# A change to a kernel

A Trainium2 kernel in Tile for eight cores. Each change is traced through the code before it is run; then its result is given, and at the end why.

## The inputs

From the reference program:

~~~python
D_MODEL = 1024
BATCH = 1
SEQ = 256
DEPTH = 2
CHUNK = 64
Q_BLOCK = 128
EPS = 1e-6
N_HEADS = 6
NOPE_DIM = 128
ROPE_DIM = 64
V_DIM = 128
Q_LORA = 384
KV_LORA = 256
ROPE_THETA = 10000.0
ATTN_WIDTH = N_HEADS * V_DIM
POOL_WINDOWS = (2, 4, 8, 16)
N_POOL_GROUPS = len(POOL_WINDOWS)
POOL_GROUP_DIM = 64
POOL_WIDTH = N_POOL_GROUPS * POOL_GROUP_DIM
MIX_WIDTH = ATTN_WIDTH + POOL_WIDTH
IN_COLS = Q_LORA + KV_LORA + ROPE_DIM + POOL_WIDTH
D_FF = 2816
N_EXPERTS = 8
TOP_K = 2
D_FF_EXPERT = 3584
N_DENSE = (DEPTH + 1) // 2
N_MOE = DEPTH // 2
kernel_name = "hybrid_mla_pool_moe_sandwich"
_drawn_inputs = setup_float32
def setup_float32(seed: int = 0) -> dict:
    key = jax.random.key(0)
    ks = iter(jax.random.split(key, 32))
    f32 = jnp.float32
    def w(shape, fan_in):
        return jax.random.normal(next(ks), shape, f32) * (fan_in ** -0.5)
    def gain(shape):
        return 1.0 + 0.05 * jax.random.normal(next(ks), shape, f32)
    return {
        "x": jax.random.normal(next(ks), (BATCH, SEQ, D_MODEL), f32),
        "attn_pre_g": gain((DEPTH, D_MODEL)),
        "attn_post_g": gain((DEPTH, D_MODEL)),
        "ffn_pre_g": gain((DEPTH, D_MODEL)),
        "ffn_post_g": gain((DEPTH, D_MODEL)),
        "w_in": w((DEPTH, D_MODEL, IN_COLS), D_MODEL),
        "q_norm_g": gain((DEPTH, Q_LORA)),
        "kv_norm_g": gain((DEPTH, KV_LORA)),
        "w_uq": w((DEPTH, Q_LORA, N_HEADS, NOPE_DIM + ROPE_DIM), Q_LORA),
        "w_ukv": w((DEPTH, KV_LORA, N_HEADS, NOPE_DIM + V_DIM), KV_LORA),
        "pool_w": w((DEPTH, N_POOL_GROUPS, POOL_GROUP_DIM, POOL_GROUP_DIM), POOL_GROUP_DIM),
        "pool_scale": gain((DEPTH, POOL_WIDTH)),
        "w_out": w((DEPTH, MIX_WIDTH, D_MODEL), MIX_WIDTH),
        "w_gate_d": w((N_DENSE, D_MODEL, D_FF), D_MODEL),
        "w_up_d": w((N_DENSE, D_MODEL, D_FF), D_MODEL),
        "w_down_d": w((N_DENSE, D_FF, D_MODEL), D_FF),
        "w_router": w((N_MOE, D_MODEL, N_EXPERTS), D_MODEL),
        "w_gate_e": w((N_MOE, N_EXPERTS, D_MODEL, D_FF_EXPERT), D_MODEL),
        "w_up_e": w((N_MOE, N_EXPERTS, D_MODEL, D_FF_EXPERT), D_MODEL),
        "w_down_e": w((N_MOE, N_EXPERTS, D_FF_EXPERT, D_MODEL), D_FF_EXPERT),
    }
def setup_float32(seed=0):
    import zlib
    import numpy as np
    out = dict(_drawn_inputs(seed))
    spreads = {}
    factors = {}
    for name, (base, spread) in spreads.items():
        noise = np.random.default_rng([zlib.crc32(name.encode()), seed]).standard_normal(out[name].shape)
        drawn = base * np.exp(spread * noise) if base else spread * noise
        out[name] = __import__('jax').numpy.asarray(drawn.astype(out[name].dtype))
    for name, factor in factors.items():
        out[name] = (out[name] * factor).astype(out[name].dtype)
    return out
def setup_inputs():
    return {k: jnp.asarray(v).astype(jnp.bfloat16) for k, v in setup_float32(0).items()}
~~~

## The kernel

This version passes the check below. Parts that the changes do not touch are left out, as marked.

~~~python
import contextlib
import numpy as np
import concourse.bass as bass
import concourse.tile as tile
from concourse import mybir
BF = mybir.dt.bfloat16
F32 = mybir.dt.float32
F16 = mybir.dt.float16
U32 = mybir.dt.uint32
AF = mybir.ActivationFunctionType
OP = mybir.AluOpType
AX = mybir.AxisListType
G8 = [list(range(8))]
C = 96
X = 128
B = dict(z0=1, a0=5, h0=1.5, f0a=0.5, f0=9.5, z1=9.5, a1=7)
W = dict(start=20, g0=9, tr=2, zo=3, z=22, sm=3, av=3, out0=8, out1=4, outf=13, sum=3, res0=4, res1=3, res2=15, h0=18, dn=3, rt=28, ps=4)
EPS = 1e-6
SCALE = 192.0 ** -0.5
NEG = -1.0e30
def input_shard_spec():
    c8 = ("core_a", "core_b", "hbm")
    return {
        "x": (None, c8, None),
        "w_out": (None, c8, None),
        "w_gate_d": (None, None, c8),
        "w_up_d": (None, None, c8),
        "w_down_d": (None, c8, None),
        "w_gate_e": (None, c8, None, None),
        "w_up_e": (None, c8, None, None),
        "w_down_e": (None, c8, None, None),
    }
def _tables():
    import ml_dtypes
    b16 = ml_dtypes.bfloat16
    p = np.arange(128)
    ident = np.eye(128, dtype=np.float32)
    z = np.zeros((128, 48), np.float32)
    z[p, 16 + p % 16] = 1.0
    tri = (p[:, None] < p[None, :]).astype(np.float32)
    cb = np.zeros((128, 624), np.float32)
    cb[:, 0:128] = ident
    cb[:, 128:176] = z
    cb[:, 176:304] = tri
    cb[0, 304:368] = 1.0
    cb[0, 432:496] = NEG
    for q in range(4):
        cb[q, 496 + 32 * q:528 + 32 * q] = 1.0
    qm = (p[:, None] % 32 == p[None, :] % 32).astype(np.float32)
    inv = 1.0 / (10000.0 ** (np.arange(0, 64, 2, dtype=np.float32) / 64.0))
    ang = np.arange(256, dtype=np.float32)[None, :] * inv.astype(np.float32)[:, None]
    cos, sin = np.cos(ang), np.sin(ang)
    cosf = np.concatenate([cos, cos], 0)
    sinf = np.concatenate([-sin, sin], 0)
    cf = np.zeros((128, 512), np.float32)
    cf[:, 0:128] = qm
    cf[0:64, 128:384] = cosf * SCALE
    cf[64:128, 128:384] = sinf * SCALE
    cf[:, 384:512] = 1 + np.arange(128)[None, :]
    pf = np.zeros((8, 128, 76), np.float32)
    pa = np.zeros((8, 128, 768), np.float32)
    t = np.arange(256)
    for c in range(8):
        for h in (0, 64):
            pf[c, h:h + 64, 0:32] = cosf[:, 32 * c:32 * c + 32]
            pf[c, h:h + 64, 32:64] = sinf[:, 32 * c:32 * c + 32]
        pf[c, :, 64] = 1.0 if c < 6 else 0.0
        pf[c, :, 65] = 1.0 if c == 6 else 0.0
        pf[c, :, 66] = 1.0 if c == 7 else 0.0
        pf[c, :, 67 + c] = 1.0
        if c >= 6:
            for half in range(2):
                win = (2, 4, 8, 16)[(c - 6) * 2 + half]
                start = np.maximum(t + 1 - win, 0)
                cnt = (t + 1 - start).astype(np.float32)
                a = ((t[None, :] >= start[:, None]) & (t[None, :] <= t[:, None])) / cnt[:, None]
                a = (a - np.eye(256)).T
# ... lines 78 to 81 left out
def kernel(tc, ins, outs):
    nc = tc.nc
    E = mybir.EngineType
    with tc.manual_schedule(engines={E.PE, E.Activation, E.DVE, E.SP}):
        _body(tc, ins, outs)
def _body(tc, ins, outs):
    nc = tc.nc
    EN = mybir.EngineType
    out = outs[0]
    cb_np, cf_np, pf_np, pa_np = _tables()
    cb_d = nc.inline_tensor(cb_np, name="tab_cb")
    cf_d = nc.inline_tensor(cf_np, name="tab_cf")
    pf_d = nc.inline_tensor(pf_np, name="tab_pf")
    pa_d = nc.inline_tensor(pa_np, name="tab_pa")
    SYNC = mybir.DependencyInfo(mybir.DependencyClass.Sync, mybir.DependencyReason.DATA)
    def after(inst, ev):
        if ev is not None:
            tc.add_manual_dep(inst.ins, ev.ins.name, SYNC, reason="pace")
        return inst
    LNEXP, SILU = "natural_log_exp_and_others", "silu_and_others"
    st = contextlib.ExitStack()
    with st:
        P = st.enter_context(tc.sbuf_pool(name="pers", bufs=1))
        GA = st.enter_context(tc.sbuf_pool(name="wa", bufs=2))
        GB = st.enter_context(tc.sbuf_pool(name="wb", bufs=4))
        PS = st.enter_context(tc.psum_pool(name="ps", bufs=8))
        def bank(dt=F32):
            return PS.tile([128, 512 if dt == F32 else 1024], dt, tag="bank", name="bank")
        def ring(pool=None):
            return (pool or GA).tile([128, 12288], BF, tag="ring", name="ring")
        ones = P.tile([128, 128], BF, name="ones")
        nc.vector.memset(ones[:], 1.0)
        epst = P.tile([128, 1], F32, name="epst")
        nc.vector.memset(epst[:], EPS)
        ln32 = P.tile([128, 1], F32, name="ln32")
        nc.vector.memset(ln32[:], float(np.log(32.0)))
        fill = P.tile([128, 256], BF, name="fill")
        nc.vector.memset(fill[:], 0.0)
        def warm(n):
            if n > 0:
                sc = bank()
                for _ in range(n):
                    nc.tensor.matmul(sc[:, 0:256], ones[:], fill[:], start=True, stop=True)
        w_in_t = {}
        def load_w_in(l, ev=None):
            t = ring()
            v = t[:].rearrange("p (k c) -> p k c", k=8)
            src = ins["w_in"][l].rearrange("(k p) c -> p k c", p=128)
            for a, b in ((384, 704), (0, 384), (704, 960)):
                after(nc.sync.dma_start(out=v[:, :, a:b], in_=src[:, :, a:b]), ev)
            w_in_t[l] = v
        def rope_columns(v, ev=None):
            for r in range(2):
                after(nc.gpsimd.tensor_copy(out=v[:, :, 960 + 64 * r:1024 + 64 * r], in_=v[:, :, 640:704]), ev)
                after(nc.gpsimd.tensor_copy(out=v[:, :, 1088 + 64 * r:1120 + 64 * r], in_=v[:, :, 672:704]), ev)
                after(nc.gpsimd.tensor_copy(out=v[:, :, 1120 + 64 * r:1152 + 64 * r], in_=v[:, :, 640:672]), ev)
        xb = P.tile([128, 256], BF, name="xb")
        cb = P.tile([128, 624], BF, name="cb")
        cf = P.tile([128, 512], F32, name="cf")
        qmat = cf[:, 0:128]
        ctab = cf[:, 128:384]
        iota = cf[:, 384:512]
        ident = cb[:, 0:128]
        gnames = ("attn_pre_g", "attn_post_g", "ffn_pre_g", "ffn_post_g")
        grow = P.tile([4, 8, 256], BF, name="grow")
        t0 = ring()
        w0 = t0[:].rearrange("p (k c) -> p k c", k=8)
        w_in_t[0] = w0
        wsrc = ins["w_in"][0].rearrange("(k p) c -> p k c", p=128)
        nc.sync.dma_start(out=w0[:, :, 384:704], in_=wsrc[:, :, 384:704])
        for q in range(4):
            (nc.scalar if q % 2 == 0 else nc.sync).dma_start(out=xb[q * 32:q * 32 + 32],
                                                             in_=ins["x"][0][:, q * 256:q * 256 + 256])
        nc.scalar.dma_start(out=cf[:, 0:128], in_=cf_d[:, 0:128])
        nc.sync.dma_start(out=cb[:], in_=cb_d[:, :])
        for i, nm in enumerate(gnames):
            nc.gpsimd.dma_start(out=grow[:, 2 * i:2 * i + 2],
                                                           in_=ins[nm].rearrange("l (q j) -> q l j", q=4))
        nc.sync.dma_start(out=w0[:, :, 0:384], in_=wsrc[:, :, 0:384])
        nc.sync.dma_start(out=w0[:, :, 704:960], in_=wsrc[:, :, 704:960])
        nc.scalar.preload_act_table_set(LNEXP)
        pid = nc.sync.partition_id()
        head = nc.sync.snap(pid % 6)
        pf = P.tile([128, 76], F32, name="pf")
        nc.sync.dma_start(out=pf[:], in_=pf_d[bass.ds(pid, 1), :, :].rearrange("o p w -> p (o w)"))
        at = {}
        def load_qkv(l, ev=None):
            qg = P.tile([128, 5], BF, name=f"qg{l}")
            after(nc.sync.dma_start(out=qg[:, 0:3], in_=ins["q_norm_g"][l].rearrange("(k p) -> p k", p=128)), ev)
            after(nc.sync.dma_start(out=qg[:, 3:5], in_=ins["kv_norm_g"][l].rearrange("(k p) -> p k", p=128)), ev)
            qgf = P.tile([128, 5], F32, name=f"qgf{l}")
            wuq = P.tile([128, 3, 256], BF, tag="wuq", name=f"wuq{l}")
            after(nc.sync.dma_start(
                out=wuq[:, :, 0:192],
                in_=ins["w_uq"][l].rearrange("(k p) h d -> p k h d", p=128)[:, :, bass.ds(head, 1), :]
                .rearrange("p k o d -> p k (o d)")), ev)
            wkv = P.tile([128, 2, 256], BF, tag="wkv", name=f"wkv{l}")
            after(nc.sync.dma_start(
                out=wkv[:],
                in_=ins["w_ukv"][l].rearrange("(k p) h d -> p k h d", p=128)[:, :, bass.ds(head, 1), :]
                .rearrange("p k o d -> p k (o d)")), ev)
            at["qkv", l] = (wuq, wkv, qgf)
            at["qkv_raw", l] = qg
        def fold_gains(l):
            wuq, wkv, qgf = at["qkv", l]
            fuq = P.tile([128, 3, 256], F16, tag="fuq", name=f"fuq{l}")
            fkv = P.tile([128, 2, 256], F16, tag="fkv", name=f"fkv{l}")
            for k in range(3):
                nc.vector.tensor_scalar(out=fuq[:, k, 0:192], in0=wuq[:, k, 0:192], scalar1=qgf[:, k:k + 1],
                                        scalar2=None, op0=OP.mult)
            for k in range(2):
                nc.scalar.activation(out=fkv[:, k], in_=wkv[:, k], func=AF.Copy, scale=qgf[:, 3 + k:4 + k])
            nc.vector.tensor_copy(out=fuq[:, :, 192:224], in_=fuq[:, :, 160:192])
            nc.vector.tensor_copy(out=fuq[:, :, 224:256], in_=fuq[:, :, 128:160])
            pw, psc = at["pool_raw", l]
            wp = P.tile([128, 2, 128], F16, tag="wp", name=f"wp{l}")
            for ch in range(2):
                nc.vector.scalar_tensor_tensor(out=wp[:, ch], in0=pw[:, ch], scalar=pf[:, 65 + ch:66 + ch],
                                               in1=psc[:, ch * 128:ch * 128 + 128], op0=OP.mult, op1=OP.mult)
            return fuq, fkv, wp
        def load_pool(l, ev=None):
            pw = P.tile([128, 2, 128], BF, tag="pw", name=f"pw{l}")
            nc.gpsimd.memset(pw[:], 0.0)
            for h in range(2):
                after(nc.sync.dma_start(out=pw[h * 64:h * 64 + 64, :, h * 64:h * 64 + 64],
                                        in_=ins["pool_w"][l].rearrange("(c h) i d -> h i c d", h=2)[h]), ev)
            psc = P.tile([128, 256], BF, tag="psc", name=f"psc{l}")
            after(nc.sync.dma_start(out=psc[:], in_=ins["pool_scale"][l].partition_broadcast(128)), ev)
            at["pool_raw", l] = (pw, psc)
        def prepare(l, ev=None):
            rope_columns(w_in_t[l], ev)
            after(nc.gpsimd.tensor_copy(out=at["qkv", l][2][:], in_=at["qkv_raw", l][:]), ev)
        def load_rest(l, ev=None):
            wo = P.tile([128, 1024], BF, tag="wo", name=f"wo{l}")
            after(nc.sync.dma_start(out=wo[:], in_=ins["w_out"][l]), ev)
            at["rest", l] = wo
        load_qkv(0)
        load_pool(0)
        prepare(0)
        pa = P.tile([128, 768], F16, name="pa")
        def load_tables(ev):
            after(nc.sync.dma_start(out=cf[:, 128:512], in_=cf_d[:, 128:512]), ev)
            after(nc.sync.dma_start(out=pa[:], in_=pa_d[bass.ds(pid, 1), :, :].rearrange("o p w -> p (o w)")), ev)
        dense = ring()
        wgd = dense[:, 0:2816].rearrange("p (k f) -> p k f", k=8)
# ... lines 227 to 229 left out
        def q_dense(ev):
            after(nc.sync.dma_start(out=wgd, in_=ins["w_gate_d"][0].rearrange("(k p) f -> p k f", p=128)), ev)
            after(nc.sync.dma_start(out=wud, in_=ins["w_up_d"][0].rearrange("(k p) f -> p k f", p=128)), ev)
        def q_dense_down(ev):
            after(nc.sync.dma_start(out=wdd[:, 0:2], in_=ins["w_down_d"][0, 0:256].rearrange("(c p) d -> p c d", p=128)), ev)
            after(nc.sync.dma_start(out=wdd[0:96, 2], in_=ins["w_down_d"][0, 256:352]), ev)
        def moe_views(t):
            return (t[:, 0:4096].rearrange("p (k f) -> p k f", k=8),
                    t[:, 4096:8192].rearrange("p (k f) -> p k f", k=8),
                    t[:, 8192:12288].rearrange("p (c d) -> p c d", c=4))
# ... lines 240 to 242 left out
        def moe_piece(g, piece, part, ev):
            if piece == 0 and part != 1:
                groups.append(moe_views(ring(GB if g < 4 or g == 6 else GA)))
            a, b, d = groups[g]
            lo, hi = {None: (0, 2), 0: (0, 1), 1: (1, 2)}[part]
            if piece < 8:
                w, src = (a, wgs) if piece < 4 else (b, wus)
                if g < 6:
                    k, c = slice(piece % 4 * 2 + lo, piece % 4 * 2 + hi), slice(0, 512)
                else:
                    k = slice(piece % 2 * 4 + 2 * lo, piece % 2 * 4 + 2 * hi)
                    c = slice(piece % 4 // 2 * 256, piece % 4 // 2 * 256 + 256)
                after(nc.sync.dma_start(out=w[:, k, c], in_=src[:, k, g * 512 + c.start:g * 512 + c.stop]), ev)
            else:
                c = slice(512 * lo, 512 * hi)
                after(nc.sync.dma_start(out=d[:, piece - 8, c], in_=wds[:, g * 4 + piece - 8, c]), ev)
        moe_list = [(g, p, None) for g in range(7) for p in range(12)]
        def moe_burst(n, ev):
            while n > 0 and moe_list:
                g, p, part = moe_list.pop(0)
                if part is None and n < 1:
                    moe_list.insert(0, (g, p, 1))
                    part = 0
                n -= 1 if part is None else 0.5
                moe_piece(g, p, part, ev)
        zsend = P.tile([128, 8, 32], F16, name="zsend")
        vp = P.tile([128, 2, 2, 128], F16, name="vp")
        nc.gpsimd.memset(vp[:], 0.0)
        gbt = P.tile([128, 8, 256], BF, name="gbt")
        def gain(i, eng):
            gps = bank()
            nc.tensor.matmul(gps[:], cb[0:4, 496:624], grow[:, 2 * i:2 * i + 2].rearrange("p a b -> p (a b)"),
                             start=True, stop=True)
            o = gbt[:, 2 * i:2 * i + 2].rearrange("p a b -> p (a b)")
            if eng == 0:
                nc.vector.tensor_copy(out=o, in_=gps[:])
            else:
                nc.scalar.copy(out=o, in_=gps[:])
        gb = {(nm, l): gbt[:, 2 * i + l] for i, nm in enumerate(gnames) for l in range(2)}
        def coll(dst, src, **kw):
            with tc.collective(replica_groups=G8, shared_outs=[dst], sems=1) as cc:
                (r,) = cc.sems
                inc = cc.remote_dma_broadcast_einops(dst, src, remote_sem=r, **kw)
                cc.wait_inc(r, inc, acquire=[dst])
        def rsqrt_mean(o, tot):
            nc.scalar.activation(out=o, in_=tot, func=AF.Ln, scale=1.0 / 1024, bias=epst[:])
            nc.scalar.activation(out=o, in_=o, func=AF.Exp, scale=-0.5)
        def transposed(h):
            hT = P.tile([128, 2, 4, 32], F16, tag="hT", name="hT")
            pts = [bank(F16) for _ in range(2)]
            for jj in range(2):
                nc.tensor.transpose(pts[jj][:, 0:128], h[:, jj * 128:jj * 128 + 128], idh[:])
            warm(W["tr"])
            nc.scalar.copy(out=hT[:, 0].rearrange("p b c -> p (b c)"), in_=pts[0][:, 0:128])
            ev = nc.vector.tensor_copy(out=hT[:, 1].rearrange("p b c -> p (b c)"), in_=pts[1][:, 0:128])
            return hT, ev
        def jhalf(w, n):
            return w.rearrange("p (q n j) -> p n q j", n=2, q=4)[:, n]
# ... lines 301 to 314 left out
        def residual(recv, gpost, gpre, mid=None):
            pt = summed(recv)
            stat = P.tile([128, 2, 3], F32, tag="stat", name="stat")
            junk = P.tile([128, 256], BF, tag="junk", name="junk")
            junk2 = P.tile([128, 256], F32, tag="junk2", name="junk2")
            u = P.tile([128, 256], F32, tag="u", name="u")
            sp = bank()
            for n in range(2):
                s_ = slice(n * 128, n * 128 + 128)
                nc.vector.tensor_tensor(out=u[:, s_], in0=pt[n][:, 0:128], in1=gpost[:, s_], op=OP.mult)
                nc.scalar.activation(out=junk[:, s_], in_=pt[n][:, 0:128], func=AF.Square, accum_out=stat[:, n, 0:1])
                nc.vector.scalar_tensor_tensor(out=junk2[:, s_], in0=u[:, s_], scalar=2.0, in1=x[:, s_],
                                               op0=OP.mult, op1=OP.mult, accum_out=stat[:, n, 1:2])
                nc.vector.scalar_tensor_tensor(out=junk2[:, s_], in0=u[:, s_], scalar=1.0, in1=u[:, s_],
                                               op0=OP.mult, op1=OP.mult, accum_out=stat[:, n, 2:3])
                warm(W[f"res{n}"])
                nc.tensor.matmul(sp[:, 0:3], qmat, stat[:, n], start=(n == 0), stop=(n == 1))
            if mid is None:
                warm(W["res2"])
            if mid is not None:
                mid[0](u)
                mid[1]()
            r1 = P.tile([128, 1], F32, tag="r1", name="r1")
            ss = P.tile([128, 2], F32, tag="ss", name="ss")
            a = P.tile([128, 1], F32, tag="a", name="a")
            r2 = P.tile([128, 1], F32, tag="r2", name="r2")
            tot = P.tile([128, 1], F32, tag="tot", name="tot", bufs=2) if mid is None else None
            nc.scalar.activation(out=r1[:], in_=sp[:, 0:1], func=AF.Ln, scale=1.0 / 1024, bias=epst[:])
            nc.scalar.copy(out=ss[:], in_=sp[:, 1:3])
            nc.scalar.activation(out=r1[:], in_=r1[:], func=AF.Exp, scale=-0.5)
            nc.scalar.activation(out=a[:], in_=ss[:, 1:2], func=AF.Identity, scale=r1[:], bias=ss[:, 0:1])
            nc.scalar.activation(out=r2[:], in_=a[:], func=AF.Ln, scale=r1[:], bias=state["tot"][:])
            nc.scalar.activation(out=r2[:], in_=r2[:], func=AF.Exp, scale=-0.5, bias=ln32[:])
            nc.vector.scalar_tensor_tensor(out=x[:], in0=u[:], scalar=r1[:], in1=x[:], op0=OP.mult, op1=OP.add)
            if mid is not None:
                mid[2](r1)
            h = P.tile([128, 256], F16, tag="h", name="h")
            for n in range(2):
                s_ = slice(n * 128, n * 128 + 128)
                hi = nc.vector.scalar_tensor_tensor(out=h[:, s_], in0=x[:, s_], scalar=r2[:], in1=gpre[:, s_],
                                                    op0=OP.mult, op1=OP.mult)
            if mid is None:
                nc.vector.scalar_tensor_tensor(out=tot[:], in0=a[:], scalar=r1[:], in1=state["tot"][:], op0=OP.mult, op1=OP.add)
                state["tot"] = tot
            return h, hi, r1, r2
        def send_partials(mms, dt, parts=2, late=None):
            recv = [P.tile([128, 1024], dt, tag=f"recv{n}", name=f"recv{n}") for n in range(2)]
            part = P.tile([128, 2, 1024], dt, tag="part", name="part")
# ... lines 363 to 370 left out
            pace = P.tile([128, 256], BF, tag="junk", name="pace")
# ... lines 372 to 380 left out
        def perm(t):
            return t.rearrange("p (s b i) -> p b s i", b=2, i=16)
        def attention(l, hT, bursts, idle=None):
            win = w_in_t[l]
            zkv, zq, zr, zu = [bank() for _ in range(4)]
            def zmm(bk, o, c0):
                for i, k in enumerate((0, 2, 4, 6, 1, 3, 5, 7)):
                    nc.tensor.matmul(bk[:, o * 32:o * 32 + 32], win[:, k, c0:c0 + 128],
                                     hT[:, k % 2, k // 2, :], start=(i == 0), stop=(i == 7))
# ... lines 390 to 393 left out
            sq = P.tile([128, 5, 32], BF, tag="sq", name="sq")
# ... lines 395 to 407 left out
            rz = P.tile([128, 64], F32, tag="rz", name="rz")
            nc.scalar.activation(out=rz[:], in_=sp[:, 0:64], func=AF.Ln, bias=epst[:])
            nc.scalar.activation(out=rz[:], in_=rz[:], func=AF.Exp, scale=-0.5)
            k1 = P.tile([128, 32], F32, tag="k1", name="k1")
            k2 = P.tile([128, 32], F32, tag="k2", name="k2")
            nc.vector.tensor_tensor(out=k1[:], in0=zr[:, 0:32], in1=pf[:, 0:32], op=OP.mult)
            nc.vector.tensor_tensor(out=k2[:], in0=zr[:, 32:64], in1=pf[:, 32:64], op=OP.mult)
            nc.vector.tensor_tensor(out=zsend[:, 7, :], in0=k1[:], in1=k2[:], op=OP.add)
            nc.vector.tensor_copy(out=zsend[:, 5:7].rearrange("p a b -> p (a b)"), in_=zu[:, 0:64])
            nc.vector.tensor_tensor(out=zsend[:, 3:5], in0=zkv[:, 0:64].rearrange("p (c t) -> p c t", c=2),
                                    in1=rz[:, 32:64].unsqueeze(1).to_broadcast([128, 2, 32]), op=OP.mult)
            zi = nc.vector.tensor_tensor(out=zsend[:, 0:3], in0=zq[:, 0:96].rearrange("p (c t) -> p c t", c=3),
                                         in1=rz[:, 0:32].unsqueeze(1).to_broadcast([128, 3, 32]), op=OP.mult)
            warm(W["z"])
            zall = P.tile([128, 8, 256], F16, tag="all", name="zall")
            coll(zall[:], zsend[:].rearrange("p a b -> p (a b)"), repeat="R p f -> S p R f")
            bursts[0](zi)
            fuq, fkv, wp = fold_gains(l)
            wo = at["rest", l]
            def zc(ch):
                return zall[:, :, ch * 32:ch * 32 + 32]
            zt = P.tile([128, 4, 8, 32], F16, tag="zt", name="zt")
# ... lines 430 to 432 left out
            def zb(ch, blk):
                return zt[:, ch - 3, blk * 4:blk * 4 + 4, :].rearrange("p a b -> p (a b)")
# ... lines 435 to 443 left out
            qn = P.tile([128, 256], F16, tag="qn", name="qn")
            nc.scalar.activation(out=qn[:], in_=qp[:, 0:256], func=AF.Copy, scale=SCALE)
            kn = P.tile([128, 256], F16, tag="kn", name="kn")
            nc.scalar.copy(out=kn[:], in_=kp[:, 0:256])
            qr = P.tile([128, 256], F16, tag="qr", name="qr")
# ... lines 449 to 472 left out
            v = P.tile([128, 2, 128], F16, tag="v", name="v")
            nc.scalar.copy(out=v[:].rearrange("p a b -> p (a b)"), in_=vpp[:, 0:256])
            mx = P.tile([128, 2], F32, tag="mx", name="mx")
            sm = P.tile([128, 2], F32, tag="sm", name="sm")
            ri = P.tile([128, 2], F32, tag="ri", name="ri")
            pe = P.tile([128, 384], F16, tag="pe", name="pe")
            pT = P.tile([128, 384], F16, tag="pT", name="pT")
            dg = P.tile([128, 2, 128], F16, tag="dg", name="dg")
# ... lines 481 to 504 left out
            aT = P.tile([128, 2, 8, 16], F16, tag="aT", name="aT")
# ... lines 506 to 511 left out
            def mms(b, n, i):
                bk = bank()
                nc.tensor.matmul(bk[:, 0:256], aT[:, b].rearrange("p s i -> p (s i)"),
                                 jhalf(wo[:], n)[:, 2 * i:2 * i + 2], start=True, stop=True)
                return bk
# ... lines 517 to 522 left out
        ss0 = P.tile([128, 1], F32, name="ss0")
        junk0 = P.tile([128, 256], BF, tag="junk", name="junk0")
        nc.scalar.activation(out=junk0[:], in_=xb[:], func=AF.Square, accum_out=ss0[:])
        x = P.tile([128, 256], F32, name="x")
        nc.vector.tensor_copy(out=x[:], in_=xb[:])
        idh = P.tile([128, 128], F16, name="idh")
        nc.vector.tensor_copy(out=idh[:], in_=ident)
        warm(W["start"])
        p0 = bank()
        nc.tensor.matmul(p0[:, 0:1], qmat, ss0[:], start=True, stop=True)
        r0 = P.tile([128, 1], F32, tag="r2", name="r0")
        rsqrt_mean(r0[:], p0[:, 0:1])
        tot0 = P.tile([128, 1], F32, tag="tot", name="tot0", bufs=2)
        gain(0, 0)
        warm(W["g0"])
        h = P.tile([128, 256], F16, tag="h", name="h")
# ... lines 539 to 542 left out
        def z0_event(ev):
            load_tables(ev)
            load_rest(0, ev)
            q_dense(ev)
            moe_burst(B["z0"], ev)
        def a0_event(ev):
            q_dense_down(ev)
            moe_burst(B["a0"], ev)
        def idle0():
            for i in range(1, 4):
                gain(i, 1)
# ... lines 554 to 556 left out
        hT, ev = transposed(h)
        warm(W["h0"])
        hall = P.tile([128, 8, 256], F16, tag="all", name="hall")
# ... lines 560 to 565 left out
        gT = P.tile([128, 3, 2, 8, 16], BF, tag="gT", name="gT")
        for fc in range(3):
# ... lines 568 to 574 left out
            sg = P.tile([128, 512], F32, tag="sg", name="sg")
            nc.scalar.activation(out=sg[0:m, 0:256], in_=gu[0:m, 0:256], func=AF.Silu)
            nc.vector.tensor_tensor(out=gT[0:m, fc], in0=perm(sg[0:m, 0:256]), in1=perm(gu[0:m, 256:512]), op=OP.mult)
        nc.scalar.preload_act_table_set(LNEXP)
        def dmms(b, n, i):
            bk = bank()
            for fc in range(3):
                m = 128 if fc < 2 else 96
                nc.tensor.matmul(bk[:, 0:256], gT[0:m, fc, b].rearrange("p s i -> p (s i)"),
                                 jhalf(wdd[0:m, fc], n)[:, 2 * i:2 * i + 2], start=(fc == 0), stop=(fc == 2))
            return bk
        warm(W["dn"])
        recv, e = send_partials(dmms, BF, late=lambda ev: moe_burst(B["f0a"], ev))
        warm(W["outf"])
        prepare(1, e)
        moe_burst(B["f0"], e)
        wr = P.tile([128, 8, 8], BF, name="wr")
        after(nc.sync.dma_start(out=wr[:], in_=ins["w_router"][0].rearrange("(k p) e -> p k e", p=128)), e)
        gpk = P.tile([128, 8], BF, name="gpk")
        after(nc.sync.dma_start(out=gpk[:], in_=ins["ffn_pre_g"][1].rearrange("(k p) -> p k", p=128)), e)
        h, _, _, _ = residual(recv, gb["ffn_post_g", 0], gb["attn_pre_g", 1])
        hT, _ = transposed(h)
        wrf = P.tile([128, 8, 8], F32, name="wrf")
        idf = P.tile([128, 128], F32, name="idf")
        lx = P.tile([32, 8], F32, name="lx")
        def logits(t, dst_bank):
            pt = bank()
            for jj in range(2):
                nc.tensor.transpose(pt[:, jj * 128:jj * 128 + 128], t[:, jj * 128:jj * 128 + 128], idf[:])
            tT = P.tile([128, 2, 4, 32], F32, tag="tT", name="tT")
            nc.vector.tensor_copy(out=tT[:].rearrange("p a b c -> p (a b c)"), in_=pt[:, 0:256])
            return tT
        def logits_mm(tT, bk):
            for k in range(8):
                nc.tensor.matmul(bk[0:32, 0:8], tT[:, k % 2, k // 2, :], wrf[:, k, :], start=(k == 0), stop=(k == 7))
        def z1_event(ev):
            moe_burst(B["z1"], ev)
            after(nc.gpsimd.tensor_copy(out=idf[:], in_=ident), ev)
            after(nc.gpsimd.tensor_tensor(out=wrf[:], in0=wr[:], in1=gpk[:].unsqueeze(2).to_broadcast([128, 8, 8]), op=OP.mult), ev)
        def idle1():
            tT = logits(x, None)
            lb = bank()
            logits_mm(tT, lb)
            nc.vector.tensor_copy(out=lx[:], in_=lb[0:32, 0:8])
        recv = attention(1, hT, (z1_event, lambda ev: moe_burst(B["a1"], ev)), idle1)
        hold = {}
        def mid0(u):
            hold["tT"] = logits(u, None)
        def mid1():
            hold["lb"] = bank()
            logits_mm(hold["tT"], hold["lb"])
        hm = P.tile([128, 4, 2, 256], F16, tag="all", name="hm")
        lg = P.tile([32, 8], F32, name="lg")
        v8 = P.tile([32, 8], F32, name="v8")
        gt = P.tile([32, 4], F32, name="gt")
        def top(r1):
            nc.vector.scalar_tensor_tensor(out=lg[:], in0=hold["lb"][0:32, 0:8], scalar=r1[0:32], in1=lx[:], op0=OP.mult, op1=OP.add)
            nc.vector.max(out=v8[:], in_=lg[:])
            nc.vector.tensor_tensor(out=gt[:, 0:1], in0=v8[:, 1:2], in1=v8[:, 0:1], op=OP.subtract)
# ... lines 634 to 636 left out
        i8 = P.tile([32, 8], U32, name="i8")
        nc.vector.max_index(out=i8[:], in_max=v8[:], in_values=lg[:])
        i8f = P.tile([32, 2], F32, name="i8f")
        nc.vector.tensor_scalar(out=i8f[:], in0=i8[:, 0:2], scalar1=1.0, scalar2=None, op0=OP.add)
        m0 = P.tile([32, 8], F32, name="m0")
        m1 = P.tile([32, 8], F32, name="m1")
        gs = P.tile([32, 8], F32, name="gs")
# ... lines 644 to 649 left out
        ge = P.tile([128, 2], F32, name="ge")
        hmv = hm[:].rearrange("p q b f -> p (q b) f")
        with tc.collective(replica_groups=G8, shared_outs=[hmv, ge[:]], sems=2) as cc:
            i0 = cc.remote_dma_broadcast_einops(hmv, h[:], remote_sem=cc.sems[0],
                                                repeat="R (q i) f -> S (R i) q f", sizes=dict(q=8))
            i1 = cc.remote_dma_broadcast_einops(ge[:], gs[:], remote_sem=cc.sems[1],
                                                rearrange="R (b i) S -> S (R i) b", sizes=dict(b=2))
            cc.wait_inc(cc.sems[1], i1, acquire=[ge[:]])
            cc.wait_inc(cc.sems[0], i0, acquire=[hmv])
        moe_burst(99, gev)
        mkb = P.tile([128, 2], BF, name="mkb")
        nc.vector.tensor_scalar(out=mkb[:], in0=ge[:], scalar1=0.0, scalar2=None, op0=OP.is_gt)
        mk = P.tile([128, 2], F32, name="mk")
        nc.vector.tensor_scalar(out=mk[:], in0=ge[:], scalar1=0.0, scalar2=None, op0=OP.is_gt)
        yb = [bank(), bank()]
        def zero(bk, first):
            nc.tensor.matmul(bk[:, 0:4 * C], fill[:, 0:128], cb[:, 0:4 * C], start=first, stop=not first)
        for n in range(2):
            zero(yb[n], True)
        warm(W["rt"])
        pp = bank()
        tri = cb[:, 176:304]
        nc.tensor.matmul(pp[:, 0:2], tri, mkb[:, 0:2], start=True, stop=False)
        nc.tensor.matmul(pp[:, 1:2], ones[:], mkb[:, 0:1], start=False, stop=True)
        cnt = bank()
        nc.tensor.matmul(cnt[0:1, 0:1], ones[:, 0:1], mkb[:, 0:1], start=True, stop=False)
        nc.tensor.matmul(cnt[0:1, 0:1], ones[:, 0:1], mkb[:, 1:2], start=False, stop=True)
        pos = P.tile([128, 2], F32, name="pos")
        nc.vector.scalar_tensor_tensor(out=pos[:], in0=pp[:, 0:2], scalar=1.0, in1=mk[:], op0=OP.add, op1=OP.mult)
        warm(W["ps"])
        sel = P.tile([128, 2, C], F16, name="sel")
        selg = P.tile([128, 2, C], F16, name="selg")
        nc.vector.tensor_tensor(out=sel[:], in0=iota[:, 0:C].unsqueeze(1).to_broadcast([128, 2, C]),
                                in1=pos[:].unsqueeze(2).to_broadcast([128, 2, C]), op=OP.is_equal)
        hg = P.tile([128, 8, C], F16, name="hg")
# ... lines 685 to 693 left out
        cnti = P.tile([1, 1], mybir.dt.int32, name="cnti")
# ... lines 695 to 698 left out
        def overflow(ob):
            wk = ring()
            F = 256
# ... lines 702 to 709 left out
            po = P.tile([128, 2], F32, name="po")
            nc.vector.tensor_scalar(out=po[:], in0=pos[:], scalar1=float(-C), scalar2=None, op0=OP.add)
            with tc.For_i(0, 2, 1):
# ... lines 713 to 715 left out
                for half in range(2):
                    bk = bank()
                    for kk in range(4):
                        k = half * 4 + kk
                        for b in range(2):
                            nc.tensor.matmul(bk[:, kk * X:kk * X + X], hm[:, k // 2, b, (k % 2) * 128:(k % 2) * 128 + 128],
                                             s2[:, b], start=(b == 0), stop=(b == 1))
                    nc.vector.tensor_copy(out=hg2[:, half * 4:half * 4 + 4].rearrange("p a b -> p (a b)"), in_=bk[:, 0:4 * X])
                for b in range(2):
                    nc.vector.tensor_scalar(out=s2[:, b], in0=iota[:, 0:X], scalar1=po[:, b:b + 1], scalar2=ge[:, b:b + 1],
                                            op0=OP.is_equal, op1=OP.mult)
                nc.vector.tensor_scalar(out=po[:], in0=po[:], scalar1=float(-X), scalar2=None, op0=OP.add)
                tb = bank(BF)
                for b in range(2):
                    nc.tensor.transpose(tb[0:X, b * 128:b * 128 + 128], s2[:, b], ident)
                nc.vector.tensor_copy(out=sT2[:], in_=tb[0:X, 0:256])
                y2b = [bank(), bank()]
                for n in range(2):
                    nc.tensor.matmul(y2b[n][0:X, :], cb[32:33, 304:304 + X], cb[32:33, 0:512], start=True, stop=False)
                with tc.For_i(0, 3584 // F, 1) as f:
                    nc.sync.dma_start(out=wg2, in_=wgs[:, :, bass.ds(f * F, F)])
                    nc.sync.dma_start(out=wu2, in_=wus[:, :, bass.ds(f * F, F)])
                    nc.sync.dma_start(out=wd2, in_=wds[:, bass.ds(f * 2, 2), :])
                    gu = bank()
                    for w, o in ((wg2, 0), (wu2, 256)):
# ... lines 741 to 744 left out
                    sg = P.tile([128, 512], F32, tag="sg", name="sg2")[:, 0:2 * X]
                    nc.scalar.activation(out=sg, in_=gu[:, 0:2 * X], func=AF.Exp, scale=-1.0)
                    nc.vector.tensor_scalar(out=sg, in0=sg, scalar1=1.0, scalar2=None, op0=OP.add)
                    nc.vector.reciprocal(out=sg, in_=sg)
                    nc.vector.tensor_tensor(out=sg, in0=sg, in1=gu[:, 0:2 * X], op=OP.mult)
                    nc.vector.tensor_tensor(out=g2, in0=sg, in1=gu[:, 256:256 + 2 * X], op=OP.mult)
                    for c in range(2):
                        for n in range(2):
                            nc.tensor.matmul(y2b[n][0:X, :], g2[:, c * X:c * X + X], wd2[:, c, n * 512:n * 512 + 512],
                                             start=False, stop=False)
                for n in range(2):
                    nc.tensor.matmul(y2b[n][0:X, :], cb[32:33, 304:304 + X], cb[32:33, 0:512], start=False, stop=True)
                for n in range(2):
                    nc.vector.tensor_copy(out=y2[:, n * 512:n * 512 + 512], in_=y2b[n][0:X, :])
                for i in range(4):
                    nc.tensor.matmul(ob[i][:], sT2[:, (i % 2) * 128:(i % 2) * 128 + 128],
                                     jhalf(y2, i // 2), start=False, stop=False)
        selT = P.tile([C, 256], F16, name="selT")
        def down(g, gTe, ns=(0, 1), fcs=range(4)):
            wd = groups[g][2]
            for n in ns:
                for fc in fcs:
                    for q in range(4):
                        o = q * 256 + n * 128
                        nc.tensor.matmul(yb[n][:, q * C:q * C + C], wd[:, fc, o:o + 128], gTe[:, fc],
                                         start=False, stop=False)
        def gate_up(bk, w, fcs=range(4)):
            for fc in fcs:
                for k in range(8):
                    nc.tensor.matmul(bk[:, fc * C:fc * C + C], w[:, k, fc * 128:fc * 128 + 128], hg[:, k],
                                     start=(k == 0), stop=(k == 7))
        def glu(gp, up, gTe, o, n):
            sg = P.tile([128, 512], F32, tag="sg", name="sg")
            nc.scalar.activation(out=sg[:, 0:n * C], in_=gp[:, o * C:(o + n) * C], func=AF.Silu)
            nc.vector.tensor_tensor(out=gTe[:, o:o + n].rearrange("p a b -> p (a b)"), in0=sg[:, 0:n * C],
                                    in1=up[:, o * C:(o + n) * C], op=OP.mult)
        def finish_groups():
            for n in range(2):
                zero(yb[n], False)
            yt = []
            for n in range(2):
                yT = P.tile([128, 4, C], BF, tag=f"yT{n}", name=f"yT{n}")
                (nc.vector.tensor_copy if n == 0 else nc.scalar.copy)(
                    out=yT[:].rearrange("p a b -> p (a b)"), in_=yb[n][:, 0:4 * C])
                yt.append(yT)
            return yt
        def turned(yt):
            ys = P.tile([128, 2, 512], BF, tag="zt", name="ys")[0:C]
            for n in range(2):
                tb = bank(BF)
                for q in range(4):
                    nc.tensor.transpose(tb[0:C, q * 128:q * 128 + 128], yt[n][:, q], ident)
                (nc.scalar.copy if n == 0 else nc.vector.tensor_copy)(out=ys[:, n], in_=tb[0:C, 0:512])
            return ys
        prev = None
        for g in range(7):
# ... lines 801 to 808 left out
            gTe = P.tile([128, 4, C], BF, tag="gTe", name="gTe", bufs=2)
# ... lines 810 to 819 left out
        sg = P.tile([128, 512], F32, tag="sg", name="sg")
# ... lines 821 to 825 left out
        for o in (0, 2):
            nc.vector.tensor_tensor(out=gTe[:, o:o + 2].rearrange("p a b -> p (a b)"), in0=sg[:, o * C:(o + 2) * C],
                                    in1=up[o // 2][:, o * C:(o + 2) * C], op=OP.mult)
        ob = []
        for i in range(4):
            bk = bank()
            nc.tensor.matmul(bk[:], selT[:, (i % 2) * 128:(i % 2) * 128 + 128], ys[:, i // 2], start=True, stop=False)
            ob.append(bk)
        ysb = P.tile([C, 2, 4, 128], BF, name="ysb")
        for n in range(2):
            for hf in range(2):
                yd = bank()
                for fc in range(4):
                    nc.tensor.matmul(yd[0:C, 0:256], gTe[:, fc], jhalf(groups[6][2][:, fc], n)[:, 2 * hf:2 * hf + 2],
                                     start=(fc == 0), stop=(fc == 3))
                (nc.scalar.copy if hf == 0 else nc.vector.tensor_copy)(
                    out=ysb[:, n, 2 * hf:2 * hf + 2].rearrange("p a b -> p (a b)"), in_=yd[0:C, 0:256])
        total = nc.values_load(cnti[0:1, 0:1], engines=[EN.PE, EN.DVE, EN.Activation, EN.SP, EN.Pool], min_val=0, max_val=256)
        with tc.If(total > C):
            overflow(ob)
        def smms(b, n, i):
            bk = ob[n * 2 + b]
            nc.tensor.matmul(bk[:], selT[:, b * 128:b * 128 + 128], ysb[:, n].rearrange("p a b -> p (a b)"), start=False, stop=True)
            return bk
        recv, _ = send_partials(smms, BF, 1)
        pt = summed(recv)
        junk = P.tile([128, 256], BF, tag="junk", name="junkf")
        ssf = P.tile([128, 2], F32, tag="ssf", name="ssf")
        u = P.tile([128, 256], F32, tag="u", name="uf")
# ... lines 855 to 860 left out
        r1 = P.tile([128, 1], F32, tag="r1", name="rf")
        rsqrt_mean(r1[:], sp[:, 0:1])
        xo = P.tile([128, 256], BF, name="xo")
        nc.vector.scalar_tensor_tensor(out=xo[:], in0=u[:], scalar=r1[:], in1=x[:], op0=OP.mult, op1=OP.add)
        xall = P.tile([128, 8, 256], BF, tag="all", name="xall")
# ... lines 866 to 874 left out
~~~

## The check

Each version is built for the chip and then run in the instruction-level simulator with its race detector on. The run must end, and the outputs must be finite and agree with the reference within bounds. A version can fail by a data race, a semaphore race, a deadlock, NaN or inf, wrong values, a read of memory that it has not written, or a refusal by the build. The simulator fills memory that was never written with NaN and refuses most reads of bytes that still belong to an earlier tile. Tile gives a tile its slot at its first write; tiles of one tag take their slots in the order in which the code first writes them, while other ready work may be reordered; a deadlock over slots is found when the kernel is built.

## Change 1, to the kernel above

~~~diff
--- before.py
+++ after.py
@@ -13,7 +13,7 @@
 G8 = [list(range(8))]
 C = 96
 X = 128
-B = dict(z0=1, a0=5, h0=1.5, f0a=0.5, f0=9.5, z1=9.5, a1=7)
+B = dict(p0=0.5, z0=1.5, a0=5, h0=1.5, f0a=0.5, f0=11, z1=9.5, a1=7.5)
 W = dict(start=20, g0=9, tr=2, zo=3, z=22, sm=3, av=3, out0=8, out1=4, outf=13, sum=3, res0=4, res1=3, res2=15, h0=18, dn=3, rt=28, ps=4)
 EPS = 1e-6
 SCALE = 192.0 ** -0.5
@@ -38,7 +38,7 @@
     z = np.zeros((128, 48), np.float32)
     z[p, 16 + p % 16] = 1.0
     tri = (p[:, None] < p[None, :]).astype(np.float32)
-    cb = np.zeros((128, 624), np.float32)
+    cb = np.zeros((128, 752), np.float32)
     cb[:, 0:128] = ident
     cb[:, 128:176] = z
     cb[:, 176:304] = tri
@@ -46,17 +46,17 @@
     cb[0, 432:496] = NEG
     for q in range(4):
         cb[q, 496 + 32 * q:528 + 32 * q] = 1.0
+    cb[:, 624:752] = 1 + p[None, :]
     qm = (p[:, None] % 32 == p[None, :] % 32).astype(np.float32)
     inv = 1.0 / (10000.0 ** (np.arange(0, 64, 2, dtype=np.float32) / 64.0))
     ang = np.arange(256, dtype=np.float32)[None, :] * inv.astype(np.float32)[:, None]
     cos, sin = np.cos(ang), np.sin(ang)
     cosf = np.concatenate([cos, cos], 0)
     sinf = np.concatenate([-sin, sin], 0)
-    cf = np.zeros((128, 512), np.float32)
+    cf = np.zeros((128, 384), np.float32)
     cf[:, 0:128] = qm
     cf[0:64, 128:384] = cosf * SCALE
     cf[64:128, 128:384] = sinf * SCALE
-    cf[:, 384:512] = 1 + np.arange(128)[None, :]
     pf = np.zeros((8, 128, 76), np.float32)
     pa = np.zeros((8, 128, 768), np.float32)
     t = np.arange(256)
@@ -136,11 +136,11 @@
                 after(nc.gpsimd.tensor_copy(out=v[:, :, 1088 + 64 * r:1120 + 64 * r], in_=v[:, :, 672:704]), ev)
                 after(nc.gpsimd.tensor_copy(out=v[:, :, 1120 + 64 * r:1152 + 64 * r], in_=v[:, :, 640:672]), ev)
         xb = P.tile([128, 256], BF, name="xb")
-        cb = P.tile([128, 624], BF, name="cb")
-        cf = P.tile([128, 512], F32, name="cf")
+        cb = P.tile([128, 752], BF, name="cb")
+        cf = P.tile([128, 384], F32, name="cf")
         qmat = cf[:, 0:128]
         ctab = cf[:, 128:384]
-        iota = cf[:, 384:512]
+        iota = cb[:, 624:752]
         ident = cb[:, 0:128]
         gnames = ("attn_pre_g", "attn_post_g", "ffn_pre_g", "ffn_post_g")
         grow = P.tile([4, 8, 256], BF, name="grow")
@@ -153,7 +153,8 @@
             (nc.scalar if q % 2 == 0 else nc.sync).dma_start(out=xb[q * 32:q * 32 + 32],
                                                              in_=ins["x"][0][:, q * 256:q * 256 + 256])
         nc.scalar.dma_start(out=cf[:, 0:128], in_=cf_d[:, 0:128])
-        nc.sync.dma_start(out=cb[:], in_=cb_d[:, :])
+        nc.scalar.dma_start(out=cb[0:4, 304:624], in_=cb_d[0:4, 304:624])
+        nc.sync.dma_start(out=cb[:, 0:304], in_=cb_d[:, 0:304])
         for i, nm in enumerate(gnames):
             nc.gpsimd.dma_start(out=grow[:, 2 * i:2 * i + 2],
                                                            in_=ins[nm].rearrange("l (q j) -> q l j", q=4))
@@ -166,9 +167,9 @@
         nc.sync.dma_start(out=pf[:], in_=pf_d[bass.ds(pid, 1), :, :].rearrange("o p w -> p (o w)"))
         at = {}
         def load_qkv(l, ev=None):
-            qg = P.tile([128, 5], BF, name=f"qg{l}")
-            after(nc.sync.dma_start(out=qg[:, 0:3], in_=ins["q_norm_g"][l].rearrange("(k p) -> p k", p=128)), ev)
-            after(nc.sync.dma_start(out=qg[:, 3:5], in_=ins["kv_norm_g"][l].rearrange("(k p) -> p k", p=128)), ev)
+            qrow = P.tile([5, 128], BF, tag="qrow", name=f"qrow{l}")
+            after(nc.sync.dma_start(out=qrow[0:3], in_=ins["q_norm_g"][l].rearrange("(k p) -> k p", p=128)), ev)
+            after(nc.sync.dma_start(out=qrow[3:5], in_=ins["kv_norm_g"][l].rearrange("(k p) -> k p", p=128)), ev)
             qgf = P.tile([128, 5], F32, name=f"qgf{l}")
             wuq = P.tile([128, 3, 256], BF, tag="wuq", name=f"wuq{l}")
             after(nc.sync.dma_start(
@@ -181,7 +182,7 @@
                 in_=ins["w_ukv"][l].rearrange("(k p) h d -> p k h d", p=128)[:, :, bass.ds(head, 1), :]
                 .rearrange("p k o d -> p k (o d)")), ev)
             at["qkv", l] = (wuq, wkv, qgf)
-            at["qkv_raw", l] = qg
+            at["qkv_raw", l] = qrow
         def fold_gains(l):
             wuq, wkv, qgf = at["qkv", l]
             fuq = P.tile([128, 3, 256], F16, tag="fuq", name=f"fuq{l}")
@@ -210,7 +211,6 @@
             at["pool_raw", l] = (pw, psc)
         def prepare(l, ev=None):
             rope_columns(w_in_t[l], ev)
-            after(nc.gpsimd.tensor_copy(out=at["qkv", l][2][:], in_=at["qkv_raw", l][:]), ev)
         def load_rest(l, ev=None):
             wo = P.tile([128, 1024], BF, tag="wo", name=f"wo{l}")
             after(nc.sync.dma_start(out=wo[:], in_=ins["w_out"][l]), ev)
@@ -220,7 +220,8 @@
         prepare(0)
         pa = P.tile([128, 768], F16, name="pa")
         def load_tables(ev):
-            after(nc.sync.dma_start(out=cf[:, 128:512], in_=cf_d[:, 128:512]), ev)
+            after(nc.sync.dma_start(out=cf[:, 128:384], in_=cf_d[:, 128:384]), ev)
+            after(nc.sync.dma_start(out=cb[:, 624:752], in_=cb_d[:, 624:752]), ev)
             after(nc.sync.dma_start(out=pa[:], in_=pa_d[bass.ds(pid, 1), :, :].rearrange("o p w -> p (o w)")), ev)
         dense = ring()
         wgd = dense[:, 0:2816].rearrange("p (k f) -> p k f", k=8)
@@ -257,7 +258,7 @@
                 c = slice(512 * lo, 512 * hi)
                 after(nc.sync.dma_start(out=d[:, piece - 8, c], in_=wds[:, g * 4 + piece - 8, c]), ev)
         moe_list = [(g, p, None) for g in range(7) for p in range(12)]
-        def moe_burst(n, ev):
+        def moe_burst(n, ev=None):
             while n > 0 and moe_list:
                 g, p, part = moe_list.pop(0)
                 if part is None and n < 1:
@@ -265,6 +266,7 @@
                     part = 0
                 n -= 1 if part is None else 0.5
                 moe_piece(g, p, part, ev)
+        moe_burst(B["p0"])
         zsend = P.tile([128, 8, 32], F16, name="zsend")
         vp = P.tile([128, 2, 2, 128], F16, name="vp")
         nc.gpsimd.memset(vp[:], 0.0)
@@ -418,6 +420,9 @@
                                     in1=rz[:, 32:64].unsqueeze(1).to_broadcast([128, 2, 32]), op=OP.mult)
             zi = nc.vector.tensor_tensor(out=zsend[:, 0:3], in0=zq[:, 0:96].rearrange("p (c t) -> p c t", c=3),
                                          in1=rz[:, 0:32].unsqueeze(1).to_broadcast([128, 3, 32]), op=OP.mult)
+            qgp = bank(BF)
+            nc.tensor.transpose(qgp[:, 0:5], at["qkv_raw", l][:], ident[0:5, 0:5])
+            nc.scalar.copy(out=at["qkv", l][2][:], in_=qgp[:, 0:5])
             warm(W["z"])
             zall = P.tile([128, 8, 256], F16, tag="all", name="zall")
             coll(zall[:], zsend[:].rearrange("p a b -> p (a b)"), repeat="R p f -> S p R f")
@@ -588,10 +593,9 @@
         warm(W["outf"])
         prepare(1, e)
         moe_burst(B["f0"], e)
-        wr = P.tile([128, 8, 8], BF, name="wr")
-        after(nc.sync.dma_start(out=wr[:], in_=ins["w_router"][0].rearrange("(k p) e -> p k e", p=128)), e)
-        gpk = P.tile([128, 8], BF, name="gpk")
-        after(nc.sync.dma_start(out=gpk[:], in_=ins["ffn_pre_g"][1].rearrange("(k p) -> p k", p=128)), e)
+        wrow = P.tile([8, 2048], BF, tag="grow", name="wrow")
+        after(nc.sync.dma_start(out=wrow[:, 0:1024], in_=ins["w_router"][0].rearrange("(k p) e -> k (p e)", p=128)), e)
+        after(nc.sync.dma_start(out=wrow[:, 1024:1152], in_=ins["ffn_pre_g"][1].rearrange("(k p) -> k p", p=128)), e)
         h, _, _, _ = residual(recv, gb["ffn_post_g", 0], gb["attn_pre_g", 1])
         hT, _ = transposed(h)
         wrf = P.tile([128, 8, 8], F32, name="wrf")
@@ -610,8 +614,16 @@
         def z1_event(ev):
             moe_burst(B["z1"], ev)
             after(nc.gpsimd.tensor_copy(out=idf[:], in_=ident), ev)
-            after(nc.gpsimd.tensor_tensor(out=wrf[:], in0=wr[:], in1=gpk[:].unsqueeze(2).to_broadcast([128, 8, 8]), op=OP.mult), ev)
         def idle1():
+            wrp, wgp = bank(BF), bank(BF)
+            for ex in range(8):
+                nc.tensor.transpose(wrp[:, ex * 8:ex * 8 + 8],
+                                    wrow[:, 0:1024].rearrange("k (p e) -> k e p", e=8)[:, ex], ident[0:8, 0:8])
+            nc.tensor.transpose(wgp[:, 0:8], wrow[:, 1024:1152], ident[0:8, 0:8])
+            gpk = P.tile([128, 8], F32, name="gpk")
+            nc.vector.tensor_copy(out=gpk[:], in_=wgp[:, 0:8])
+            nc.vector.tensor_tensor(out=wrf[:], in0=wrp[:, 0:64].rearrange("p (e k) -> p k e", e=8),
+                                    in1=gpk[:].unsqueeze(2).to_broadcast([128, 8, 8]), op=OP.mult)
             tT = logits(x, None)
             lb = bank()
             logits_mm(tT, lb)
@@ -663,7 +675,7 @@
         nc.vector.tensor_scalar(out=mk[:], in0=ge[:], scalar1=0.0, scalar2=None, op0=OP.is_gt)
         yb = [bank(), bank()]
         def zero(bk, first):
-            nc.tensor.matmul(bk[:, 0:4 * C], fill[:, 0:128], cb[:, 0:4 * C], start=first, stop=not first)
+            nc.tensor.matmul(bk[:, 0:4 * C], fill[:, 0:128], fill[:, 0:C].unsqueeze(1).to_broadcast([128, 4, C]), start=first, stop=not first)
         for n in range(2):
             zero(yb[n], True)
         warm(W["rt"])
@@ -731,7 +743,7 @@
                 nc.vector.tensor_copy(out=sT2[:], in_=tb[0:X, 0:256])
                 y2b = [bank(), bank()]
                 for n in range(2):
-                    nc.tensor.matmul(y2b[n][0:X, :], cb[32:33, 304:304 + X], cb[32:33, 0:512], start=True, stop=False)
+                    nc.tensor.matmul(y2b[n][0:X, :], fill[:, 0:X], fill[:, 0:128].unsqueeze(1).to_broadcast([128, 4, 128]), start=True, stop=False)
                 with tc.For_i(0, 3584 // F, 1) as f:
                     nc.sync.dma_start(out=wg2, in_=wgs[:, :, bass.ds(f * F, F)])
                     nc.sync.dma_start(out=wu2, in_=wus[:, :, bass.ds(f * F, F)])
@@ -753,7 +765,7 @@
                             nc.tensor.matmul(y2b[n][0:X, :], g2[:, c * X:c * X + X], wd2[:, c, n * 512:n * 512 + 512],
                                              start=False, stop=False)
                 for n in range(2):
-                    nc.tensor.matmul(y2b[n][0:X, :], cb[32:33, 304:304 + X], cb[32:33, 0:512], start=False, stop=True)
+                    nc.tensor.matmul(y2b[n][0:X, :], fill[:, 0:X], fill[:, 0:128].unsqueeze(1).to_broadcast([128, 4, 128]), start=False, stop=True)
                 for n in range(2):
                     nc.vector.tensor_copy(out=y2[:, n * 512:n * 512 + 512], in_=y2b[n][0:X, :])
                 for i in range(4):
@@ -832,14 +844,15 @@
             nc.tensor.matmul(bk[:], selT[:, (i % 2) * 128:(i % 2) * 128 + 128], ys[:, i // 2], start=True, stop=False)
             ob.append(bk)
         ysb = P.tile([C, 2, 4, 128], BF, name="ysb")
-        for n in range(2):
-            for hf in range(2):
-                yd = bank()
-                for fc in range(4):
+        units = [(n, hf, bank()) for n in range(2) for hf in range(2)]
+        for fcs in ((0, 1, 2), (3,)):
+            for n, hf, yd in units:
+                for fc in fcs:
                     nc.tensor.matmul(yd[0:C, 0:256], gTe[:, fc], jhalf(groups[6][2][:, fc], n)[:, 2 * hf:2 * hf + 2],
                                      start=(fc == 0), stop=(fc == 3))
-                (nc.scalar.copy if hf == 0 else nc.vector.tensor_copy)(
-                    out=ysb[:, n, 2 * hf:2 * hf + 2].rearrange("p a b -> p (a b)"), in_=yd[0:C, 0:256])
+        for n, hf, yd in units:
+            (nc.scalar.copy if hf == 0 else nc.vector.tensor_copy)(
+                out=ysb[:, n, 2 * hf:2 * hf + 2].rearrange("p a b -> p (a b)"), in_=yd[0:C, 0:256])
         total = nc.values_load(cnti[0:1, 0:1], engines=[EN.PE, EN.DVE, EN.Activation, EN.SP, EN.Pool], min_val=0, max_val=256)
         with tc.If(total > C):
             overflow(ob)
~~~

### Trace

1. The diff, in order.
 - B: adds `p0=0.5`; z0 1.5, f0 11, a1 7.5.
 - `_tables`: cb becomes 752 wide, with iota in columns 624:752; cf becomes 384 wide.
 - Tiles cb and cf are resized; `iota` is now a BF view of cb.
 - cb arrives in three DMAs: [0:4, 304:624] on scalar, [:, 0:304] on sync, and [:, 624:752] in `load_tables`.
 - `qg` [128,5] becomes `qrow` [5,128], tag "qrow". The gpsimd copy to qgf leaves `prepare`.
 - `moe_burst` gets a default ev and a call at `p0`.
 - attention: a transpose of qrow into a BF bank and a scalar copy into qgf.
 - `wr`/`gpk` become `wrow` [8,2048], tag "grow"; wrf is built in `idle1` from banks wrp and wgp.
 - The zeroing matmuls take `fill` instead of cb.
 - The last down products use four banks open together, fc 0..2 and then fc 3.

2. Does anything read cb bytes that no DMA now writes? Unwritten are rows 4..127 of columns 304:624. Printed readers are ident (0:128), tri (176:304), `cb[0:4, 496:624]` in `gain`, and iota. The old readers of those bytes, `cb[:, 0:4 * C]`, `cb[32:33, 304:304 + X]` and `cb[32:33, 0:512]`, are replaced in `zero` and at both overflow places. The mask tables at `cb[0, 304:368]` and `cb[0, 432:496]` are in row 0, which the scalar DMA loads. Their reader in attention is left out. Every printed reader is covered.

3. Is iota right in BF? `1 + p[None, :]` broadcast over rows gives 1..128 along columns, all exact with an 8-bit significand. The cast is in a left-out line of `_tables`. In `sel`, in0 is BF and in1 is F32 pos; the Trainium skill says VectorE computes in fp32 and converts each stream on load, so the equality is exact. Overflow's `tensor_scalar` compares with F32 po likewise. `z0_event` calls `load_tables` in layer 0, before any routing. cf[:, 128:384] is still fully written, and qmat is unmoved.

4. Is qgf written before use? `qrow[0:3]` and `qrow[3:5]` fill all five rows. The transpose takes [5,128] with ident [5,5], giving [128,5] in a BF bank, dtype equal to the input. Column k at partition p is gain k*128+p, as before. Five 2-byte elements is odd: the Trainium skill says an odd transpose zeroes the half-word after the last element. That is column 5 of qgp, which nothing reads. The scalar copy reads 0:5 into F32, legal for ScalarE from PSUM, and precedes `fold_gains(l)`, qgf's only printed reader. The removed gpsimd copy guarded nothing else.

5. Can qrow's single slot deadlock? The second layer's qrow needs the first's transpose done. `load_qkv(1)` is in a left-out line, but neither printed event of layer 0 calls it, and wuq, also one slot, is read by `fold_gains`, later than the transpose. qrow is therefore freed earlier than a slot already shared the same way.

6. wrow shares grow's slot: grow is 8*256*2 = 4096 bytes per partition, wrow 2048*2 = 4096. grow's readers are `gain(0)` and `gain(1..3)` in `idle0`, all in layer 0; wrow's DMAs come after the dense partials. Tile orders the reuse. Read columns 0:1024 and 1024:1152 are both written. The tail is never read.

7. The wrf indices. wrow row k holds (p e). For ex=0 the stationary operand takes every eighth element: wrp[p, k] = w[k*128+p, 0]. ex=3 fills columns 24..31, ex=7 fills 56..63. Each starts on 16 bytes with an even count, so pairs are aligned words. The read `"p (e k) -> p k e"` restores [p, k, e]. gpk[p, k] is broadcast over e. The tensor_tensor has one PSUM input, which VectorE permits. Do the transposes clear bits that matter? Each clears its bank's bits, but nothing accumulates there, so no data is lost. `logits_mm` in `idle1` and later in `mid1` follow the write; idf is still made by gpsimd.

8. Banks in `idle1`: wrp and wgp are held together, then pt waits at worst for the DVE read of them, which depends only on earlier PE work. How many banks attention holds at its idle call is in left-out lines; two extra would have to meet seven held for a hang. Printed holders, zkv, zq, zr, zu and sp, have readers ahead of the collective. No cycle is visible.

9. `p0`: n=0.5 pops (0,0,None), reinserts (0,0,1), runs part 0, k 0:1, and appends group 0. z0=1.5 pops (0,0,1) without appending, k 1:2, n=1, then (0,1,None), n=0. With `late` called once, totals run 0.5, 2, 7, 8.5, 9, 20, 29.5, 37; the half at 8 is finished by f0a, and that at 29 by a1. Piece 36 opens group 3, the fourth tile of GB with four bufs. The last call takes the rest in order. A second call of `late` would only shift halves. wgs is in the left-out lines just before `moe_piece`, and groups in those just before `q_dense`.

10. Zeroing operands: `fill` is written by a memset on DVE at the start. Moving [128,4,96] gives 384 columns against `bk[:, 0:4 * C]`; [128,4,128] gives 512 against y2b. K is 128 on both sides. A 3-D moving operand against a 2-D output also appears in `mms` through jhalf. Products are exactly zero; first clears bits, later ones add zero.

11. The final four banks: ob holds 4, units hold 4, total 8 of 8. Does another stay live? yb was copied in `finish_groups`, tb in `turned`, and `up` is last read by the printed gTe multiply ahead of ob. hold["lb"], pp and the like have earlier consumers. So each slot a unit needs is freed by an instruction earlier in order. Trips: unit (0,0) runs fc 0 start, 1, 2, then the others, then fc 3 stop; each has its own bank, so one group's `first_mm` cannot clear another's bits. Copies then free all four before the If, so overflow has four banks again: y2b 2 plus gu 1, with bk or tb briefly.

12. Space: cb +256 bytes, cf -512, qrow +256, two small tiles gone, wrow in an existing slot. Growth is negligible.

13. Weighing: no fault is found. The tightest new access is the eighth bank in the final block; it closes because the `up[o // 2]` reads and yT copies precede ob. The riskiest read, iota from the separately loaded cb columns, is closed by the new DMA in `load_tables`. The residual doubt is the unseen bank count at the idle call. Forecast: a pass.

Verdict before the run: it passes the check (chance of passing: 86 in 100).

### Result

The version passed the check.

## Why change 1 passed

A near version read memory that it had not written, or went out of bounds:

~~~text
concourse.bass_interp.WorkerFailure: Worker process crashed during simulation: 1 (exit code 1), 2 (exit code 1), 4 (exit code 1), 5 (exit code 1), 6 (exit code 1), 8 (exit code 1)
Worker 1 raised RuntimeError: Attempt to read data for sbuf tensor cb_117 (id: 11) accessed memory that's partially uninitialized
(The other workers' errors are in this exception's `raised`, and on stderr.)
~~~

From that version to this one:

~~~diff
--- before.py
+++ after.py
@@ -676,5 +676,5 @@
         yb = [bank(), bank()]
         def zero(bk, first):
-            nc.tensor.matmul(bk[:, 0:4 * C], fill[:, 0:128], cb[:, 0:4 * C], start=first, stop=not first)
+            nc.tensor.matmul(bk[:, 0:4 * C], fill[:, 0:128], fill[:, 0:C].unsqueeze(1).to_broadcast([128, 4, C]), start=first, stop=not first)
         for n in range(2):
             zero(yb[n], True)
@@ -744,5 +744,5 @@
                 y2b = [bank(), bank()]
                 for n in range(2):
-                    nc.tensor.matmul(y2b[n][0:X, :], cb[32:33, 304:304 + X], cb[32:33, 0:512], start=True, stop=False)
+                    nc.tensor.matmul(y2b[n][0:X, :], fill[:, 0:X], fill[:, 0:128].unsqueeze(1).to_broadcast([128, 4, 128]), start=True, stop=False)
                 with tc.For_i(0, 3584 // F, 1) as f:
                     nc.sync.dma_start(out=wg2, in_=wgs[:, :, bass.ds(f * F, F)])
@@ -766,5 +766,5 @@
                                              start=False, stop=False)
                 for n in range(2):
-                    nc.tensor.matmul(y2b[n][0:X, :], cb[32:33, 304:304 + X], cb[32:33, 0:512], start=False, stop=True)
+                    nc.tensor.matmul(y2b[n][0:X, :], fill[:, 0:X], fill[:, 0:128].unsqueeze(1).to_broadcast([128, 4, 128]), start=False, stop=True)
                 for n in range(2):
                     nc.vector.tensor_copy(out=y2[:, n * 512:n * 512 + 512], in_=y2b[n][0:X, :])
~~~

The risk lies in splitting the single `cb` load into pieces. `cb[0:4, 304:624]`, `cb[:, 0:304]` and `cb[:, 624:752]` leave rows 4..127 of columns 304:624 unwritten.

Before the change one DMA filled all of `cb`, so the old zeroing operand `cb[:, 0:4 * C]`, columns 0:384, was safe to read. In the near version that operand stands unchanged and reaches columns 304:384 of unwritten rows. That matches "Attempt to read data for sbuf tensor cb_117 ... partially uninitialized". The message names no instruction; `zero` is likely, because it runs on every path, while the overflow arm lies under `tc.If(total > C)`. That arm's operands `cb[32:33, 304:304 + X]` and `cb[32:33, 0:512]` would read unwritten bytes of row 32 too; whether it was entered is not shown.

The multiply by `fill` does not excuse the read: by the message, the simulator refuses it. Here `fill[:, 0:C].unsqueeze(1).to_broadcast([128, 4, C])` supplies 4*96 = 384 columns and the overflow form 4*128 = 512, all from a tile set by `nc.vector.memset(fill[:], 0.0)`. The other printed readers stay inside the loaded pieces: ident 0:128, tri 176:304, `cb[0:4, 496:624]` and iota 624:752. The rule, that bytes must be written before a plain matmul reads them as an operand, comes from the check and the message.

On a chip. No chip run of this version is shown, and a pass in the simulator leaves that open.

The trace in hindsight. The forecast was right. Step 2 decided it: it names rows 4..127 of columns 304:624 as unwritten and lists `zero` and both overflow places as the old readers, now replaced. Step 12 is false in "two small tiles gone": `qg0`, `qg1` and `wr` go, which is three, while `gpk` remains as F32. Step 8 rested on left-out lines of attention for the bank count at the idle call, and step 5 on the unprinted place of `load_qkv(1)`; the pass settles both, as no slot deadlock was reported. Step 8's list of printed holders is also incomplete: it leaves out `qgp`, read ahead of the collective, and `qp`, `kp` and `vpp`, whose printed readers come after it. Step 11's order of `finish_groups` and `turned` also rested on left-out lines.

To carry over. When one whole-tile load is split into partial loads, list the rows and columns left unwritten and check every remaining reader against them, including operands used only as dummies in multiply-by-zero matmuls and in conditional arms.
